# A change to a kernel

A Trainium2 kernel in Tile for eight cores. Each change is traced through the code before it is run; then its result is given, and at the end why.

## The inputs

From the reference program:

~~~python
D_MODEL = 2048
BATCH = 1
SEQ = 512
DEPTH = 1
HEAD_DIM = 128
N_HEADS = D_MODEL // HEAD_DIM
N_FOX_HEADS = N_HEADS // 2
N_NSA_HEADS = N_HEADS - N_FOX_HEADS
NSA_GROUP = 4
NSA_KV_HEADS = N_NSA_HEADS // NSA_GROUP
D_MIX = (N_FOX_HEADS + N_NSA_HEADS) * HEAD_DIM
CMP_BLOCK = 32
CMP_STRIDE = 16
SLC_BLOCK = 64
SLC_TOPK = 16
WINDOW = 512
Q_BLOCK = 128
D_FF = -(-8 * D_MODEL // (3 * 256)) * 256
RMS_EPS = 1e-6
NEG_INF = -1e30
FORCE_SCORE = 1e9
FOX_W = N_FOX_HEADS * HEAD_DIM
NSA_W = N_NSA_HEADS * HEAD_DIM
KV_W = NSA_KV_HEADS * HEAD_DIM
IN_SPLITS = (FOX_W, FOX_W, FOX_W, N_FOX_HEADS, NSA_W, KV_W, KV_W, KV_W, KV_W, KV_W, KV_W, 3 * N_NSA_HEADS)
IN_WIDTH = sum(IN_SPLITS)
kernel_name = "hybrid_fox_nsa_parallel_heads"
_drawn_inputs = setup_float32
def setup_float32(seed: int = 0) -> dict:
    key = jax.random.key(0)
    ks = jax.random.split(key, 20)
    f32 = jnp.float32
    nrm = lambda k, shape, s: jax.random.normal(k, shape, f32) * s
    gain = lambda k, shape: 1.0 + 0.02 * jax.random.normal(k, shape, f32)
    L = DEPTH
    return {
        "x": nrm(ks[0], (BATCH, SEQ, D_MODEL), 1.0),
        "attn_norm": gain(ks[1], (L, D_MODEL)),
        "w_in": nrm(ks[2], (L, D_MODEL, IN_WIDTH), D_MODEL ** -0.5),
        "fox_forget_bias": 3.0 + 0.5 * jax.random.normal(ks[3], (L, N_FOX_HEADS), f32),
        "fox_q_norm": gain(ks[4], (L, HEAD_DIM)),
        "fox_k_norm": gain(ks[5], (L, HEAD_DIM)),
        "nsa_q_norm": gain(ks[6], (L, HEAD_DIM)),
        "cmp_k_norm": gain(ks[7], (L, HEAD_DIM)),
        "slc_k_norm": gain(ks[8], (L, HEAD_DIM)),
        "win_k_norm": gain(ks[9], (L, HEAD_DIM)),
        "cmp_pos_k": nrm(ks[10], (L, CMP_BLOCK, HEAD_DIM), 0.02),
        "cmp_pos_v": nrm(ks[11], (L, CMP_BLOCK, HEAD_DIM), 0.02),
        "cmp_w_k": nrm(ks[12], (L, CMP_BLOCK, HEAD_DIM, HEAD_DIM), (CMP_BLOCK * HEAD_DIM) ** -0.5),
        "cmp_w_v": nrm(ks[13], (L, CMP_BLOCK, HEAD_DIM, HEAD_DIM), (CMP_BLOCK * HEAD_DIM) ** -0.5),
        "w_out": nrm(ks[14], (L, D_MIX, D_MODEL), D_MIX ** -0.5),
        "ffn_norm": gain(ks[15], (L, D_MODEL)),
        "w_gate": nrm(ks[16], (L, D_MODEL, D_FF), D_MODEL ** -0.5),
        "w_up": nrm(ks[17], (L, D_MODEL, D_FF), D_MODEL ** -0.5),
        "w_down": nrm(ks[18], (L, D_FF, D_MODEL), D_FF ** -0.5),
    }
def setup_float32(seed=0):
    import zlib
    import numpy as np
    out = dict(_drawn_inputs(seed))
    spreads = {}
    factors = {'attn_norm': 4.775,
     'fox_q_norm': 8.0,
     'fox_k_norm': 8.0,
     'nsa_q_norm': 8.0,
     'cmp_k_norm': 8.0,
     'slc_k_norm': 8.0,
     'win_k_norm': 8.0,
     'cmp_pos_k': 31.684,
     'cmp_pos_v': 25.34,
     'ffn_norm': 3.953}
    for name, (base, spread) in spreads.items():
        noise = np.random.default_rng([zlib.crc32(name.encode()), seed]).standard_normal(out[name].shape)
        drawn = base * np.exp(spread * noise) if base else spread * noise
        out[name] = __import__('jax').numpy.asarray(drawn.astype(out[name].dtype))
    for name, factor in factors.items():
        out[name] = (out[name] * factor).astype(out[name].dtype)
    return out
def setup_inputs():
    return {k: jnp.asarray(v).astype(jnp.bfloat16) for k, v in setup_float32(0).items()}
~~~

## The kernel

This version passes the check below.

~~~python
import numpy as np
import concourse.bass as bass
from concourse import mybir
BF = mybir.dt.bfloat16
F32 = mybir.dt.float32
F16 = mybir.dt.float16
I32 = mybir.dt.int32
ACT = mybir.ActivationFunctionType
ALU = mybir.AluOpType
AX = mybir.AxisListType
G8 = [list(range(8))]
NEG = -1e30
EPS = 1e-6
SC = 128.0 ** -0.5
NT = 4
def input_shard_spec():
    c8 = ("core_a", "core_b", "hbm")
    return {
        "cmp_pos_k": (None, c8, None),
        "cmp_pos_v": (None, c8, None),
        "cmp_w_k": (None, c8, None, None),
        "cmp_w_v": (None, c8, None, None),
        "w_out": (None, None, c8),
        "w_gate": (None, None, c8),
        "w_up": (None, None, c8),
        "w_down": (None, c8, None),
    }
def kernel(tc, ins, outs):
    nc = tc.nc
    out = outs[0][0]
    x_d = ins["x"][0]
    w_in = ins["w_in"][0].rearrange("(k p) c -> p k c", p=128)
    pid = nc.sync.partition_id()
    pid_v = nc.vector.partition_id()
    grp_v = pid_v // 4
    grp_a = nc.scalar.partition_id() // 4
    tab_np = np.zeros((8, 8), dtype=np.float32)
    tab_np[:, 0] = np.exp2(-np.arange(1, 9))
    tab_np[4:6, 1] = 1.0
    tab_np[6:8, 2] = 1.0
    tab_np[0:4, 3] = 1.0
    tab_np[4:8, 4] = -0.5
    tab_d = nc.inline_tensor(tab_np, name="core_tab")
    with (
        tc.sbuf_pool(name="cst", bufs=1) as cst,
        tc.sbuf_pool(name="wts", bufs=1) as wts,
        tc.sbuf_pool(name="act", bufs=1) as actp,
        tc.sbuf_pool(name="wk", bufs=2) as wk,
        tc.psum_pool(name="ps_mm", bufs=3) as ps_mm,
        tc.psum_pool(name="ps_s", bufs=2) as ps_s,
        tc.psum_pool(name="ps_t", bufs=2) as ps_t,
        tc.psum_pool(name="ps_o", bufs=1) as ps_o,
    ):
        nc.scalar.preload_act_table_set("natural_log_exp_and_others")
        ld = nc.sync.dma_start
        vec = cst.tile([128, 128], BF, name="vec")
        vec2 = cst.tile([128, 128], BF, name="vec2")
        xb = [actp.tile([128, 2048], BF, name=f"xb{t}", tag=f"xb{t}") for t in range(NT)]
        win = {n: wts.tile([128, 16, c], BF, name="win_" + n, tag="win_" + n) for n, c in
               (("kv", 128), ("kh", 68), ("qn", 128), ("kf", 128), ("qf", 128), ("vf", 128))}
        wout = wts.tile([128, 16, 256], BF, name="wout")
        wg = [wts.tile([128, 4, 704], BF, name=f"wg{i}") for i in range(4)]
        wx = wts.tile([128, 16, 128], BF, name="wx")
        wc = wts.tile([128, 2, 4, 128], BF, name="wc")
        xown = actp.tile([128, NT, 256], BF, name="xown")
        tab = cst.tile([128, 8], F32, name="tab")
        slope = tab[:, 0:1]
        fbias = cst.tile([128, 1], BF, name="fbias")
        nc.vector.memset(vec[:], 0.0)
        nc.vector.memset(vec2[:], 0.0)
        ld(out=vec[0:16, :], in_=ins["attn_norm"][0].rearrange("(k p) -> k p", p=128))
        def wpiece(name, c0, off, n, k0=0, k1=16):
            with nc.allow_non_contiguous_dma(reason="narrow gate columns"):
                return ld(out=win[name][:, k0:k1, c0:c0 + n], in_=w_in[:, k0:k1, bass.ds(off, n)])
        lds = []
        def load_x(t):
            lds.append(ld(out=xb[t][:], in_=x_d[t * 128:(t + 1) * 128, :]))
        for t in range(NT):
            load_x(t)
        for k0 in (0, 8):
            lds.append(wpiece("kv", 0, pid * 128 + (pid + 2) // 8 * 256 + 4104, 128, k0, k0 + 8))
        ld(out=tab[:], in_=tab_d[bass.ds(pid, 1), :].partition_broadcast(128))
        for i, n in enumerate(["fox_q_norm", "fox_k_norm", "nsa_q_norm", "cmp_k_norm", "slc_k_norm", "win_k_norm"]):
            ld(out=vec2[16 + i:17 + i, :], in_=ins[n][0:1, :])
        ld(out=vec2[22:24, :], in_=ins["ffn_norm"][0].rearrange("(k p) -> k p", p=128)[bass.ds(pid * 2, 2), :])
        ld(out=vec2[32:36, :], in_=ins["cmp_pos_k"][0])
        ld(out=vec2[36:40, :], in_=ins["cmp_pos_v"][0])
        lds.append(wpiece("kh", 0, pid * 64 + pid // 4 * 256 + 4872, 64))
        wpiece("kh", 64, pid + 3072, 1)
        wpiece("kh", 65, pid * 3 + 5640, 3)
        ld(out=fbias[:], in_=ins["fox_forget_bias"][0:1, bass.ds(pid, 1)].partition_broadcast(128))
        for k0 in (0, 8):
            lds.append(wpiece("qn", 0, pid * 128 + 3080, 128, k0, k0 + 8))
        for n, off in (("kf", 1024), ("qf", 0), ("vf", 2048)):
            for k0 in (0, 8):
                lds.append(wpiece(n, 0, pid * 128 + off, 128, k0, k0 + 8))
                if n == "qf" and k0 == 8:
                    gated = lds[-1]
            if n == "kf":
                for j, nn in enumerate(("cmp_w_k", "cmp_w_v")):
                    lds.append(ld(out=wc[:, j], in_=ins[nn][0].rearrange("l d e -> d l e")))
        lds.append(ld(out=wout[:, 0:8], in_=ins["w_out"][0].rearrange("(k p) c -> p k c", p=128)[:, 0:8]))
        lds.append(ld(out=wout[:, 8:16], in_=ins["w_out"][0].rearrange("(k p) c -> p k c", p=128)[:, 8:16]))
        lds.append(ld(out=xown[:], in_=x_d.rearrange("(t p) c -> p t c", p=128)[:, :, bass.ds(pid * 256, 256)]))
        wg_d = ins["w_gate"][0].rearrange("(k p) c -> p k c", p=128)
        wu_d = ins["w_up"][0].rearrange("(k p) c -> p k c", p=128)
        for i in range(4):
            for j in (0, 2):
                lds.append(ld(out=wg[i][:, j:j + 2], in_=wg_d[:, i * 4 + j:i * 4 + j + 2, :]))
        wu, wdn = [], []
        WU = ("kv", "qn", "kf", "qf")
        WD = ("xT0", "xT1", "xT2", "xT3", "vf", "kh")
        def load_wu(i):
            wu.append(wts.tile([128, 4, 704], BF, name=f"wu{i}", tag="win_" + WU[i]))
            for j in (0, 2):
                lds.append(ld(out=wu[i][:, j:j + 2], in_=wu_d[:, i * 4 + j:i * 4 + j + 2, :]))
        def load_wd(k):
            n_ = 128 if k < 5 else 64
            if k < 4:
                wdn.append(actp.tile([128, 2048], BF, name=f"wdn{k}", tag=WD[k]))
            else:
                wdn.append(wts.tile([128, 2048], BF, name=f"wdn{k}", tag="win_" + WD[k]))
            lds.append(ld(out=wdn[k][0:n_, :], in_=ins["w_down"][0][k * 128:k * 128 + n_, :]))
        def chain_loads():
            for a, b in zip(lds[3:], lds):
                tc.add_manual_dep(a.ins, b.ins.name, mybir.DependencyInfo(mybir.DependencyClass.Sync, mybir.DependencyReason.DATA),
                                  reason="few loads in flight")
        ones = cst.tile([128, 128], F32, name="ones")
        nc.vector.memset(ones[:], 1.0)
        zero = cst.tile([128, 128], F32, name="zero")
        nc.vector.memset(zero[:], 0.0)
        identf = cst.tile([128, 128], F32, name="identf")
        nc.gpsimd.affine_select(out=identf[:], in_=ones[:], compare_op=ALU.is_equal, fill=0.0, base=0,
                                pattern=[[-1, 128]], channel_multiplier=1)
        ident = cst.tile([128, 128], BF, name="ident")
        nc.vector.tensor_copy(ident[:], identf[:])
        ident16 = cst.tile([128, 128], F16, name="ident16")
        nc.vector.tensor_copy(ident16[:], identf[:])
        epst = cst.tile([128, 1], F32, name="epst")
        nc.vector.memset(epst[:], EPS)
        ones_bf = cst.tile([128, 128], BF, name="ones_bf")
        nc.vector.memset(ones_bf[:], 1.0)
        onec = cst.tile([128, 1], F32, name="onec")
        nc.vector.memset(onec[:], 1.0)
        mhalf = cst.tile([128, 1], F32, name="mhalf")
        nc.vector.memset(mhalf[:], -0.5)
        open_sends, turn = [], [0]
        def close_sends():
            while open_sends:
                cc, slot, src = open_sends.pop(0)
                cc.wait_inc(slot, nc.gpsimd.remote_dma_broadcast_local_sem_inc, acquire_for_writing=[src], block_collective=True)
        def exchange(dst, src, repeat=None, rearrange=None):
            stream = "abc"[turn[0] % 3]
            turn[0] += 1
            with tc.collective(replica_groups=G8, shared_outs=[dst], sems=2, stream=stream) as cc:
                recv, done = cc.sems
                inc = cc.remote_dma_broadcast_einops(dst, src, remote_sem=recv, repeat=repeat, rearrange=rearrange, local_sem=done)
                cc.wait_inc(recv, inc, acquire=[dst])
            close_sends()
            open_sends.append((cc, done, src))
        def rstd(dst, ms_in, scale):
            p, n = dst.shape[0], dst.shape[-1]
            tmp = wk.tile([128, 32], F32, name="rs_tmp")
            nc.scalar.activation(tmp[0:p, 0:n], ms_in, ACT.Ln, bias=epst[0:p], scale=scale)
            nc.scalar.activation(dst, tmp[0:p, 0:n], ACT.Exp, scale=-0.5)
        gT = cst.tile([128, 128], F32, name="gT")
        def gains(v, c0, c1):
            gps = ps_t.tile([128, 1024], BF, name="tp")
            nc.tensor.transpose(gps[:, 0:128], v[:], ident[:])
            nc.vector.tensor_copy(gT[:, c0:c1], gps[:, c0:c1])
        xT = [actp.tile([128, 16, 128], F16, name=f"xT{t}", tag=f"xT{t}") for t in range(NT)]
        hxs = {}
        def stats(t):
            hxs[t] = wk.tile([128, 2048], F16, name="hx", tag="hx")
            ssx = wk.tile([128, 2], F32, name="ssx")
            nc.scalar.activation(hxs[t][:], xb[t][:], ACT.Square, accum_out=ssx[:, 0:1])
            rx = wk.tile([128, 1], F32, name="rx")
            rstd(rx[:], ssx[:, 0:1], 1.0 / 2048)
            return rx
        def scale(t, rx):
            nc.vector.tensor_scalar(out=hxs[t][:], in0=xb[t][:], scalar1=rx[:], scalar2=None, op0=ALU.mult)
        def xpose(t, i):
            tp = ps_t.tile([128, 1024], F16, name="tp")
            for j in range(8):
                k = i * 8 + j
                nc.tensor.transpose(tp[:, j * 128:(j + 1) * 128], hxs[t][:, k * 128:(k + 1) * 128], ident16[:])
            return tp
        def xevac(t, i, tp, act=False):
            if act:
                for j in range(8):
                    nc.scalar.mul(xT[t][:, i * 8 + j, :], tp[:, j * 128:(j + 1) * 128], gT[:, i * 8 + j:i * 8 + j + 1])
            else:
                nc.vector.tensor_tensor(out=xT[t][:, i * 8:i * 8 + 8, :], in0=tp[:].rearrange("p (a b) -> p a b", a=8),
                                        in1=gT[:, i * 8:i * 8 + 8].unsqueeze(2).to_broadcast([128, 8, 128]), op=ALU.mult)
        hT = {n: actp.tile([128, 512], F16, name=n + "T") for n in ("qf", "kf", "qn", "ks", "kw")}
        vf = actp.tile([128, NT, 128], F16, name="vf")
        vnsa = actp.tile([128, NT, 2, 128], F16, name="vnsa")
        kvp = actp.tile([128, 512], F16, name="kvp")
        kvall = actp.tile([128, 8, 512], F16, name="kvall")
        khp = actp.tile([128, NT, 64], F16, name="khp")
        khall = actp.tile([128, 8, NT, 64], F16, name="khall", tag="khall")
        fb = actp.tile([128, 512], F32, name="fb")
        z = actp.tile([128, NT, 4], F32, name="z")
        gates = actp.tile([128, NT, 3], F32, name="gates")
        kcT = actp.tile([128, 32], F16, name="kcT")
        vcT = actp.tile([128, 128], F16, name="vcT")
        nc.vector.memset(vcT[:], 0.0)
        vc = actp.tile([128, 128], F16, name="vc")
        pc = actp.tile([128, NT, 128], F16, name="pc")
        nc.vector.memset(pc[:], 0.0)
        oT = [actp.tile([128, 2, 128], F16, name=f"oT{t}") for t in range(NT)]
        x1 = [actp.tile([128, 256], F32, name=f"x1_{t}") for t in range(NT)]
        pay = [actp.tile([128, 258], BF, name=f"pay{t}") for t in range(NT)]
        fin = [actp.tile([128, 256], BF, name=f"fin{t}") for t in range(NT)]
        oall, x1all = {}, {}
        ut = cst.tile([128, 128], F32, name="ut")
        nc.gpsimd.affine_select(out=ut[:], in_=ones[:], compare_op=ALU.is_ge, fill=0.0, base=0,
                                pattern=[[1, 128]], channel_multiplier=-1)
        trib = cst.tile([128, 128], BF, name="trib")
        nc.gpsimd.affine_select(out=trib[:], in_=zero[:], compare_op=ALU.is_ge, fill=NEG, base=0,
                                pattern=[[-1, 128]], channel_multiplier=1)
        kpos = cst.tile([128, 512], F32, name="kpos")
        nc.gpsimd.iota(kpos[:], pattern=[[1, 512]], base=0, channel_multiplier=0, allow_small_or_imprecise_dtypes=True)
        abias = cst.tile([128, 512], F32, name="abias")
        cb0 = cst.tile([128, 32], F32, name="cb0")
        cbias = cst.tile([128, NT, 32], F32, name="cbias")
        gqk = cst.tile([128, 3], F32, name="gqk")
        gkv = cst.tile([128, 3], F32, name="gkv")
        def late_consts():
            gains(vec2, 16, 40)
            nc.vector.tensor_copy(gqk[:], gT[:, 16:19])
            nc.vector.tensor_scalar(out=gqk[:, 0:1], in0=gT[:, 16:17], scalar1=SC, scalar2=None, op0=ALU.mult)
            nc.vector.tensor_scalar(out=gqk[:, 2:3], in0=gT[:, 18:19], scalar1=SC, scalar2=None, op0=ALU.mult)
            nc.vector.scalar_tensor_tensor(out=gkv[:, 0:1], in0=gT[:, 20:21], scalar=tab[:, 1:2], in1=tab[:, 3:4], op0=ALU.mult, op1=ALU.add)
            nc.vector.scalar_tensor_tensor(out=gkv[:, 1:2], in0=gT[:, 21:22], scalar=tab[:, 2:3], in1=gkv[:, 0:1], op0=ALU.mult, op1=ALU.add)
        def bias_consts():
            nc.vector.tensor_scalar(out=abias[:], in0=kpos[:], scalar1=slope, scalar2=None, op0=ALU.mult)
            nc.gpsimd.affine_select(out=abias[:, 384:512], in_=abias[:, 384:512], compare_op=ALU.is_ge, fill=NEG, base=0,
                                    pattern=[[-1, 128]], channel_multiplier=1)
            nc.vector.tensor_scalar(out=cb0[:], in0=kpos[:, 0:32], scalar1=slope, scalar2=16.0, op0=ALU.mult, op1=ALU.mult)
            for t in range(NT):
                nc.gpsimd.affine_select(out=cbias[:, t, :], in_=cb0[:], compare_op=ALU.is_ge, fill=NEG, base=128 * t - 31,
                                        pattern=[[-16, 32]], channel_multiplier=1)
        def piece_t(ps, name, t, c=128, at=None):
            at = t if at is None else at
            for k in range(16):
                nc.tensor.matmul(ps[0:c, at * 128:(at + 1) * 128], lhsT=win[name][:, k, :], rhs=xT[t][:, k, :], start=(k == 0), stop=(k == 15))
        def mm_tile():
            return ps_mm.tile([128, 512], F32, name="mm")
        def sq_of(ps):
            sq = wk.tile([128, 256], BF, name="sq")
            nc.scalar.activation(sq[:], ps[:, 0:256], ACT.Square)
            return sq
        def normed(dst, ps, sq, gain, pw):
            sp = ps_s.tile([128, 512], F32, name="s")
            nc.tensor.matmul(sp[:, 0:256], lhsT=ones_bf[:], rhs=sq[:], start=True, stop=True)
            cf = wk.tile([128, 256], F32, name="cf")
            nc.scalar.activation(cf[:], sp[:, 0:256], ACT.Ln, bias=epst[:], scale=1.0 / 128)
            nc.scalar.activation(cf[:], cf[:], ACT.Exp, scale=pw)
            return nc.vector.scalar_tensor_tensor(out=dst, in0=ps[:, 0:256], scalar=gain, in1=cf[:], op0=ALU.mult, op1=ALU.mult)
        def send_kv_a(psA, sqA):
            normed(kvp[:, 0:256], psA, sqA, gkv[:, 1:2], tab[:, 4:5])
        def send_kv_b(psB, sqB):
            last = normed(kvp[:, 256:512], psB, sqB, gkv[:, 1:2], tab[:, 4:5])
            tc.add_manual_dep(gated.ins, last.ins.name, mybir.DependencyInfo(mybir.DependencyClass.Sync, mybir.DependencyReason.DATA),
                              reason="the key exchange goes first")
            exchange(kvall[:], kvp[:], repeat="R p f -> S p R f")
        def proj_kh(ps):
            kh = wk.tile([68, 512], F32, name="kh", tag="f32s", bufs=3)
            nc.vector.tensor_copy(kh[:], ps[0:68, :])
            tp = ps_s.tile([128, 512], F32, name="s")
            for t in range(NT):
                nc.tensor.transpose(tp[:, t * 68:(t + 1) * 68], kh[:, t * 128:(t + 1) * 128], identf[0:68, 0:68])
            tv = tp[:, 0:272].rearrange("p (t c) -> p t c", t=NT)
            nc.vector.tensor_copy(khp[:], tv[:, :, 0:64])
            nc.vector.tensor_copy(z[:], tv[:, :, 64:68])
            exchange(khall[:], khp[:], repeat="R p t d -> S p R t d")
        def v_copy(ps):
            vT = wk.tile([128, 256], F16, name="vT")
            nc.scalar.copy(vT[:], ps[:, 0:256])
            return vT
        def v_fox(h, vT):
            tp = ps_t.tile([128, 1024], F16, name="tp")
            for t in range(2):
                nc.tensor.transpose(tp[:, t * 128:(t + 1) * 128], vT[:, t * 128:(t + 1) * 128], ident16[:])
            nc.vector.tensor_copy(vf[:, 2 * h:2 * h + 2, :].rearrange("p t d -> p (t d)"), tp[:, 0:256])
        def fox_gate():
            y = wk.tile([128, 4, NT], F32, name="zy")
            nc.vector.tensor_tensor(out=y[:, 0, :], in0=z[:, :, 0], in1=fbias[:].to_broadcast([128, NT]), op=ALU.add)
            nc.scalar.activation(y[:, 1, :], y[:, 0, :], ACT.Abs)
            nc.scalar.activation(y[:, 2, :], y[:, 1, :], ACT.Exp, scale=-1.0)
            nc.scalar.activation(y[:, 3, :], y[:, 2, :], ACT.Ln, bias=onec[:])
            lf = wk.tile([128, NT], F32, name="lf")
            nc.vector.scalar_tensor_tensor(out=lf[:], in0=y[:, 0, :], scalar=0.0, in1=y[:, 3, :], op0=ALU.min, op1=ALU.subtract)
            cps = ps_s.tile([128, 512], F32, name="s")
            for t in range(NT):
                lfb = wk.tile([128, 128], F32, name="lfb")
                nc.vector.tensor_scalar(out=lfb[:], in0=ones[:], scalar1=lf[:, t:t + 1], scalar2=-1.0, op0=ALU.mult, op1=ALU.mult)
                nc.tensor.matmul(cps[:, t * 128:(t + 1) * 128], lhsT=lfb[:], rhs=ut[:], start=True, stop=True)
            nc.vector.tensor_copy(fb[:, 0:128], cps[:, 0:128])
            for t in range(1, NT):
                nc.vector.tensor_scalar(out=fb[:, t * 128:(t + 1) * 128], in0=cps[:, t * 128:(t + 1) * 128],
                                        scalar1=fb[:, t * 128 - 1:t * 128], scalar2=None, op0=ALU.add)
            ge = wk.tile([128, NT, 3], F32, name="ge")
            nc.scalar.activation(ge[:], z[:, :, 1:4], ACT.Exp, scale=-1.0)
            nc.vector.tensor_scalar(out=ge[:], in0=ge[:], scalar1=1.0, scalar2=None, op0=ALU.add)
            nc.vector.reciprocal(gates[:], ge[:])
        def kv_prep():
            kv = kvall[:].rearrange("p (j g) f -> p j g f", g=2)
            nc.vector.tensor_copy(hT["ks"][:], kv[:, 2, bass.ds(grp_v, 1), :].rearrange("p o f -> p (o f)"))
            nc.scalar.copy(hT["kw"][:], kv[:, 3, bass.ds(grp_a, 1), :].rearrange("p o f -> p (o f)"))
        def v_prep():
            kh = khall[:].rearrange("p (i g h) t d -> p i g h t d", i=2, g=2)
            for i in range(2):
                nc.vector.tensor_copy(vnsa[:, :, i, :].rearrange("p t (h d) -> p h t d", h=2),
                                      kh[:, i, bass.ds(grp_v, 1)].rearrange("p o h t d -> p (o h) t d"))
        def compress():
            sel = actp.tile([128, 2, 4, 2, 31], F16, name="sel")
            kflat = kvall[:].rearrange("p r f -> p (r f)")
            cps = ps_o.tile([128, 512], F32, name="o")
            cpay = actp.tile([128, 2, 62], F32, name="cpay")
            for j in range(2):
                for g in range(2):
                    nc.vector.tensor_tensor(out=sel[:, j, :, g, :].rearrange("p i n -> p n i"), in0=kflat[:, bass.ds(pid_v * 4 + 512 * (2 * j + g), 496)].rearrange("p (n s) -> p n s", s=16)[:, :, 0:4],
                                            in1=gT[:, 32 + 4 * j:36 + 4 * j].unsqueeze(1).to_broadcast([128, 31, 4]), op=ALU.add)
            for j in range(2):
                for i in range(4):
                    nc.tensor.matmul(cps[:, j * 64:j * 64 + 62], lhsT=wc[:, j, i, :], rhs=sel[:, j, i].rearrange("p g n -> p (g n)"),
                                     start=(i == 0), stop=(i == 3))
            nc.vector.tensor_copy(cpay[:], cps[:, 0:128].rearrange("p (a b) -> p a b", a=2)[:, :, 0:62])
            return cpay
        call = actp.tile([128, 8, 2, 62], F32, name="call", tag="call")
        def compress_send(cpay):
            exchange(call[:], cpay[:], repeat="R p j n -> S p R j n")
        def compress_norm():
            raw = wk.tile([128, 2, 31], F32, name="craw", bufs=1)
            cv = call[:].rearrange("p r j (g n) -> p j g n r", g=2)
            for j in range(2):
                nc.vector.reduce_sum(raw[:, j, :], cv[:, j, bass.ds(grp_v, 1), :, :].rearrange("p o n r -> p (o n) r"), axis=AX.X)
            sq = wk.tile([128, 31], F32, name="csq", bufs=1)
            nc.vector.tensor_tensor(out=sq[:], in0=raw[:, 0, :], in1=raw[:, 0, :], op=ALU.mult)
            mp = ps_o.tile([128, 512], F32, name="o")
            nc.tensor.matmul(mp[:, 0:31], lhsT=ones[:], rhs=sq[:], start=True, stop=True)
            cr = wk.tile([128, 31], F32, name="crs", bufs=1)
            rstd(cr[:], mp[:, 0:31], 1.0 / 128)
            nc.vector.scalar_tensor_tensor(out=kcT[:, 0:31], in0=raw[:, 0, :], scalar=gT[:, 19:20], in1=cr[:], op0=ALU.mult, op1=ALU.mult)
            nc.vector.tensor_copy(vcT[:, 0:31], raw[:, 1, :])
            tp = ps_t.tile([128, 1024], F16, name="tp")
            nc.tensor.transpose(tp[:, 0:128], vcT[:], ident16[:])
            nc.scalar.copy(vc[:], tp[:, 0:128])
        pTs = {}
        um = {}
        def unit_s(b, t):
            L = 128 * (t + 1)
            qn, kn = {"f": ("qf", "kf"), "s": ("qn", "ks"), "w": ("qn", "kw")}[b]
            S = ps_s.tile([128, 512], F32, name="s")
            nc.tensor.matmul(S[:, 0:L], lhsT=hT[qn][:, t * 128:(t + 1) * 128], rhs=hT[kn][:, 0:L], start=True, stop=(b != "f"))
            if b == "f":
                nc.tensor.matmul(S[:, L - 128:L], lhsT=ident[:], rhs=trib[:], start=False, stop=True)
            bias = fb[:, 0:L] if b == "f" else abias[:, 512 - L:512]
            tb = wk.tile([128, 512], F32, name="sm_t", tag="f32s", bufs=3)
            nm = wk.tile([128, 4], F32, name="sm_n", bufs=4)
            nc.vector.tensor_tensor_reduce(out=tb[:, 0:L], in0=S[:, 0:L], in1=bias, scale=-1.0, scalar=3e38,
                                           op0=ALU.add, op1=ALU.min, accum_out=nm[:, 0:1])
            pe = wk.tile([128, 512], F16, name="sm_p", tag="sm_p", bufs=3)
            nc.scalar.activation(pe[:, 0:L], tb[:, 0:L], ACT.Exp, bias=nm[:, 0:1], scale=-1.0, accum_out=nm[:, 1:2])
            um[b, t] = (nm, pe)
        def unit_p(b, t):
            L = 128 * (t + 1)
            nm, pe = um.pop((b, t))
            nc.vector.reciprocal(nm[:, 2:3], nm[:, 1:2])
            p = wk.tile([128, 512], F16, name="p_hat", tag="p_hat", bufs=3)
            if b == "f":
                nc.vector.tensor_scalar(out=p[:, 0:L], in0=pe[:, 0:L], scalar1=nm[:, 2:3], scalar2=None, op0=ALU.mult)
            else:
                gi = 1 if b == "s" else 2
                nc.vector.tensor_scalar(out=p[:, 0:L], in0=pe[:, 0:L], scalar1=nm[:, 2:3], scalar2=gates[:, t, gi:gi + 1],
                                        op0=ALU.mult, op1=ALU.mult)
            um[b, t] = p
        def unit_t(b, t):
            transposed(um.pop((b, t)), t + 1, (b, t), 0 if b == "s" else 1)
        def transposed(p, nb, key, eng):
            tp = ps_t.tile([128, 1024], F16, name="tp")
            for j in range(nb):
                nc.tensor.transpose(tp[:, j * 128:(j + 1) * 128], p[:, j * 128:(j + 1) * 128], ident16[:])
            pT = actp.tile([128, nb * 128], F16, name="pT_%s_%d" % key)
            if eng == 0:
                nc.vector.tensor_copy(pT[:], tp[:, 0:nb * 128])
            else:
                nc.scalar.copy(pT[:], tp[:, 0:nb * 128])
            pTs[key] = pT
        def attend_cmp(h):
            t0 = 2 * h
            S = ps_s.tile([128, 512], F32, name="s")
            for t in range(2):
                nc.tensor.matmul(S[:, t * 32:t * 32 + 31], lhsT=hT["qn"][:, (t0 + t) * 128:(t0 + t + 1) * 128], rhs=kcT[:, 0:31], start=True, stop=True)
            sb = wk.tile([128, 2, 31], F32, name="c_s")
            nc.vector.tensor_tensor(out=sb[:], in0=S[:, 0:64].rearrange("p (t n) -> p t n", t=2)[:, :, 0:31], in1=cbias[:, t0:t0 + 2, 0:31], op=ALU.add)
            mx = wk.tile([128, 4, 2], F32, name="c_m")
            nc.vector.reduce_max(mx[:, 0, :], sb[:], axis=AX.X)
            nc.vector.tensor_scalar(out=mx[:, 1, :], in0=mx[:, 0, :], scalar1=-1e29, scalar2=None, op0=ALU.max)
            nc.vector.tensor_tensor(out=sb[:], in0=sb[:], in1=mx[:, 1, :].unsqueeze(2).to_broadcast([128, 2, 31]), op=ALU.subtract)
            nc.scalar.activation(sb[:], sb[:], ACT.Exp)
            return sb, mx
        def cmp_probs(h, sb, mx):
            t0 = 2 * h
            nc.vector.reduce_sum(mx[:, 2, :], sb[:], axis=AX.X)
            nc.vector.tensor_scalar(out=mx[:, 2, :], in0=mx[:, 2, :], scalar1=1e-30, scalar2=None, op0=ALU.max)
            nc.vector.reciprocal(mx[:, 3, :], mx[:, 2, :])
            nc.vector.tensor_tensor(out=mx[:, 3, :], in0=mx[:, 3, :], in1=gates[:, t0:t0 + 2, 0], op=ALU.mult)
            nc.vector.tensor_tensor(out=pc[:, t0:t0 + 2, 0:31], in0=sb[:], in1=mx[:, 3, :].unsqueeze(2).to_broadcast([128, 2, 31]), op=ALU.mult)
        def cmp_xpose(h):
            transposed(pc[:, 2 * h:2 * h + 2, :].rearrange("p t n -> p (t n)"), 2, ("c", h), 1)
        def pv(t):
            o = ps_o.tile([128, 512], F32, name="o")
            for j in range(t + 1):
                nc.tensor.matmul(o[:, 0:128], lhsT=vf[:, j, :], rhs=pTs["f", t][:, j * 128:(j + 1) * 128], start=(j == 0), stop=(j == t))
            first = True
            for i, b in enumerate("sw"):
                for j in range(t + 1):
                    nc.tensor.matmul(o[:, 128:256], lhsT=vnsa[:, j, i, :], rhs=pTs[b, t][:, j * 128:(j + 1) * 128], start=first, stop=False)
                    first = False
            nc.tensor.matmul(o[:, 128:256], lhsT=vc[:], rhs=pTs["c", t // 2][:, (t % 2) * 128:(t % 2 + 1) * 128], start=False, stop=True)
            nc.scalar.copy(oT[t][:].rearrange("p b f -> p (b f)"), o[:, 0:256])
            oall[t] = wk.tile([128, 8, 2, 128], F16, name="oall", tag="oall", bufs=2)
            exchange(oall[t][:], oT[t][:], repeat="R p b f -> S p R b f")
        def stage_W(t):
            wp = ps_s.tile([128, 512], F32, name="s")
            n = 0
            for b in range(2):
                for rr in range(8):
                    nc.tensor.matmul(wp[:, 0:256], lhsT=oall[t][:, rr, b, :], rhs=wout[:, b * 8 + rr, :], start=(n == 0), stop=(n == 15))
                    n += 1
            nc.vector.tensor_tensor(out=x1[t][:], in0=wp[:, 0:256], in1=xown[:, t, :], op=ALU.add)
            sq = wk.tile([128, 256], BF, name="sq1")
            st = wk.tile([128, 1], F32, name="st1")
            nc.scalar.activation(sq[:], x1[t][:], ACT.Square, accum_out=st[:])
            nc.vector.tensor_copy(pay[t][:, 256:258].bitcast(F32), st[:])
            xbs[t] = wk.tile([128, 256], BF, name="x1b")
            nc.vector.tensor_copy(xbs[t][:], x1[t][:])
        xbs = {}
        def stage_Wt(t):
            xb = xbs[t]
            tp = ps_t.tile([128, 1024], BF, name="tp")
            for i in range(2):
                nc.tensor.transpose(tp[:, i * 128:(i + 1) * 128], xb[:, i * 128:(i + 1) * 128], ident[:])
            nc.vector.tensor_tensor(out=pay[t][:, 0:256].rearrange("p (a b) -> p a b", a=2),
                                    in0=tp[:, 0:256].rearrange("p (a b) -> p a b", a=2),
                                    in1=gT[:, 22:24].unsqueeze(2).to_broadcast([128, 2, 128]), op=ALU.mult)
            x1all[t] = actp.tile([128, 8, 258], BF, name=f"x1all{t}", tag=f"xb{t}")
            exchange(x1all[t][:].bitcast(I32), pay[t][:].bitcast(I32), repeat="R p f -> S p R f")
        r2s = {}
        def pre(t):
            ms = wk.tile([128, 2], F32, name="ms1")
            st = wk.tile([128, 8], F32, name="st8")
            nc.gpsimd.tensor_copy(st[:], x1all[t][:, :, 256:258].bitcast(F32).rearrange("p r o -> p (r o)"))
            for h in (4, 2, 1):
                nc.gpsimd.tensor_tensor(out=st[:, 0:h], in0=st[:, 0:h], in1=st[:, h:2 * h], op=ALU.add)
            nc.gpsimd.tensor_scalar(out=ms[:, 0:1], in0=st[:, 0:1], scalar1=1.0 / 2048, scalar2=EPS, op0=ALU.mult, op1=ALU.add)
            nc.gpsimd.tensor_tensor(out=ms[:, 1:2], in0=ms[:, 0:1], in1=mhalf[:], op=ALU.pow)
            rb = wk.tile([128, 128], F32, name="rb")
            nc.vector.tensor_scalar(out=rb[:], in0=ones[:], scalar1=ms[:, 1:2], scalar2=None, op0=ALU.mult)
            r2s[t] = rb
        def stage_GU(t, mid=None):
            def mts(ps, w, nm):
                for m in range(nm):
                    for k in range(16):
                        nc.tensor.matmul(ps[:, m * 128:(m + 1) * 128], lhsT=w(k)[:, m * 128:(m + 1) * 128],
                                         rhs=x1all[t][:, k // 2, (k % 2) * 128:(k % 2 + 1) * 128], start=(k == 0), stop=(k == 15))
            hh = wk.tile([128, 6, 128], BF, name="hh")
            pg = mm_tile()
            mts(pg, lambda k: wg[k // 4][:, k % 4, 0:512], 4)
            rp = ps_s.tile([128, 512], F32, name="s")
            nc.tensor.matmul(rp[:, 0:128], lhsT=r2s[t][:], rhs=identf[:], start=True, stop=True)
            r2 = wk.tile([128, 128], F32, name="r2")
            nc.vector.tensor_copy(r2[:], rp[:, 0:128])
            pu = mm_tile()
            mts(pu, lambda k: wu[k // 4][:, k % 4, 0:512], 4)
            px = mm_tile()
            mts(px[:, 0:128], lambda k: wg[k // 4][:, k % 4, 512:640], 1)
            mts(px[:, 128:256], lambda k: wu[k // 4][:, k % 4, 512:640], 1)
            mts(px[:, 256:384], lambda k: wx[:, k, :], 1)
            gs = wk.tile([128, 4, 128], BF, name="gs", tag="sm_p", bufs=3)
            r2b = r2[:].unsqueeze(1).to_broadcast([128, 4, 128])
            nc.vector.tensor_tensor(out=gs[:], in0=pg[:].rearrange("p (a b) -> p a b", a=4), in1=r2b, op=ALU.mult)
            sg = wk.tile([128, 4, 128], BF, name="sg", tag="p_hat", bufs=3)
            nc.scalar.activation(sg[:], gs[:], ACT.Silu)
            us = wk.tile([128, 4, 128], BF, name="us")
            nc.vector.tensor_tensor(out=us[:], in0=pu[:].rearrange("p (a b) -> p a b", a=4), in1=r2b, op=ALU.mult)
            nc.vector.tensor_tensor(out=hh[:, 0:4, :], in0=us[:], in1=sg[:], op=ALU.mult)
            if mid:
                mid()
            xs = wk.tile([128, 3, 128], BF, name="xs")
            nc.vector.tensor_tensor(out=xs[:], in0=px[:, 0:384].rearrange("p (a b) -> p a b", a=3),
                                    in1=r2[:].unsqueeze(1).to_broadcast([128, 3, 128]), op=ALU.mult)
            sx = wk.tile([128, 2, 128], BF, name="sx")
            nc.scalar.activation(sx[:, 0, :], xs[:, 0, :], ACT.Silu)
            nc.scalar.activation(sx[0:64, 1, :], xs[0:64, 2, :], ACT.Silu)
            nc.vector.tensor_tensor(out=hh[:, 4, :], in0=xs[:, 1, :], in1=sx[:, 0, :], op=ALU.mult)
            u5 = wk.tile([64, 128], BF, name="u5")
            nc.vector.tensor_copy(u5[:], xs[64:128, 2, :])
            nc.vector.tensor_tensor(out=hh[0:64, 5, :], in0=u5[:], in1=sx[0:64, 1, :], op=ALU.mult)
            return hh
        def stage_D(t, hh):
            dpay = wk.tile([128, 8, 256], BF, name="dpay", tag="hx")
            drcv = wk.tile([128, 8, 256], BF, name="drcv", tag="oall", bufs=2)
            for c in range(4):
                dp = ps_mm.tile([128, 512], F32, name="mm")
                for k in range(6):
                    np_ = 128 if k < 5 else 64
                    nc.tensor.matmul(dp[:], lhsT=hh[0:np_, k, :], rhs=wdn[k][0:np_, c * 512:(c + 1) * 512], start=(k == 0), stop=(k == 5))
                dst = dpay[:, 2 * c:2 * c + 2, :].rearrange("p a b -> p (a b)")
                if c % 2 == 0:
                    nc.scalar.copy(dst, dp[:])
                else:
                    nc.vector.tensor_copy(dst, dp[:])
            exchange(drcv[:], dpay[:], rearrange="R p S f -> S p R f")
            drs[t] = drcv
        def stage_F(t):
            drcv = drs[t]
            if t == NT - 1:
                rp = ps_o.tile([128, 512], F32, name="o")
                for rr in range(8):
                    nc.tensor.matmul(rp[:, 0:256], lhsT=ident[:], rhs=drcv[:, rr, :], start=(rr == 0), stop=(rr == 7))
                nc.vector.tensor_tensor(out=fin[t][:], in0=rp[:, 0:256], in1=x1[t][:], op=ALU.add)
            else:
                rs = wk.tile([128, 256], F32, name="dsum")
                nc.vector.reduce_sum(rs[:], drcv[:].rearrange("p r f -> p f r"), axis=AX.X)
                nc.vector.tensor_tensor(out=fin[t][:], in0=rs[:], in1=x1[t][:], op=ALU.add)
            oout = actp.tile([128, 8, 256], BF, name="oout", tag=("khall", "kvall")[t % 2])
            exchange(oout[:], fin[t][:], repeat="R p f -> S p R f")
            ld(out=out[t * 128:(t + 1) * 128, :], in_=oout[:].rearrange("p r f -> p (r f)"))
        E = mybir.EngineType
        with tc.manual_schedule(engines={E.PE, E.Activation, E.DVE, E.Pool}):
            gains(vec, 0, 16)
            rx = stats(0)
            scale(0, rx)
            tps = {}
            for t in range(NT):
                for i in range(2):
                    tps[t, i] = xpose(t, i)
                    if t == 2 and i == 1:
                        late_consts()
                        bias_consts()
                        pa, pb, pkh = mm_tile(), mm_tile(), mm_tile()
                        piece_t(pa, "kv", 0)
                        piece_t(pa, "kv", 1)
                    if i == 0 and t + 1 < NT:
                        rx = stats(t + 1)
                    xevac(t, i, tps[t, i], act=(t >= 2 and i == 1))
                    if i == 0 and t + 1 < NT:
                        scale(t + 1, rx)
            sqa = sq_of(pa)
            piece_t(pb, "kv", 2, at=0)
            send_kv_a(pa, sqa)
            piece_t(pb, "kv", 3, at=1)
            sqb = sq_of(pb)
            piece_t(pkh, "kh", 0, 68)
            send_kv_b(pb, sqb)
            for t in range(1, NT):
                piece_t(pkh, "kh", t, 68)
            load_wu(0)
            GAIN = {"qn": gqk[:, 2:3], "kf": gqk[:, 1:2], "qf": gqk[:, 0:1]}
            fillers = [(n, t) for h in range(2) for n in ("qn", "kf", "qf", "vf") for t in (2 * h, 2 * h + 1)]
            pend, cur = [], {}
            def later(n, h, ps):
                if n == "vf":
                    vT = v_copy(ps)
                    pend.append(lambda: v_fox(h, vT))
                else:
                    sq = sq_of(ps)
                    pend.append(lambda: normed(hT[n][:, h * 256:h * 256 + 256], ps, sq, GAIN[n], -0.5))
            def fill():
                n = None
                if fillers:
                    n, t = fillers.pop(0)
                    if t % 2 == 0:
                        cur[n] = mm_tile()
                    piece_t(cur[n], n, t, at=t % 2)
                todo = pend[:]
                del pend[:]
                for f in todo:
                    f()
                if n and t % 2 == 1:
                    later(n, t // 2, cur.pop(n))
                    if n == "vf" and t == 3:
                        for k in range(6):
                            load_wd(k)
                        chain_loads()
                    elif t == 3:
                        load_wu({"qn": 1, "kf": 2, "qf": 3}[n])
            fill()
            proj_kh(pkh)
            fill()
            fill()
            fox_gate()
            fill()
            kv_prep()
            cpay = compress()
            compress_send(cpay)
            units = [(b, t) for h in range(2) for bs in ("sw", "f") for t in (2 * h, 2 * h + 1) for b in bs]
            units.insert(6, None)
            nu = len(units)
            cs = {}
            for i in range(16):
                if i < nu and units[i]:
                    unit_s(*units[i])
                if i == 1:
                    v_prep()
                if 1 <= i <= nu and units[i - 1]:
                    unit_p(*units[i - 1])
                if 2 <= i < nu + 2 and units[i - 2]:
                    unit_t(*units[i - 2])
                fill()
                if i == 4:
                    compress_norm()
                if i == 5:
                    cs[0] = attend_cmp(0)
                if i == 6:
                    cmp_probs(0, *cs[0])
                if i == 7:
                    cmp_xpose(0)
                    pv(0)
                if i == 9:
                    pv(1)
                    cs[1] = attend_cmp(1)
                if i == 10:
                    cmp_probs(1, *cs[1])
                if i == 11:
                    cmp_xpose(1)
                if i == 12:
                    stage_W(0)
                if i == 13:
                    stage_Wt(0)
                if i == 14:
                    pv(2)
                    stage_W(1)
                if i == 15:
                    stage_Wt(1)
                    pre(0)
                    pv(3)
                    pre(1)
            for i in range(4):
                nc.vector.tensor_copy(wx[:, i * 4:i * 4 + 4, 0:64], wg[i][:, :, 640:704])
                nc.vector.tensor_copy(wx[:, i * 4:i * 4 + 4, 64:128], wu[i][:, :, 640:704])
            hs, drs = {}, {}
            hs[0] = stage_GU(0)
            stage_W(2)
            stage_W(3)
            stage_Wt(2)
            pre(2)
            hs[1] = stage_GU(1, mid=lambda: (stage_Wt(3), pre(3)))
            stage_D(0, hs[0])
            hs[2] = stage_GU(2, mid=lambda: stage_F(0))
            stage_D(1, hs[1])
            hs[3] = stage_GU(3, mid=lambda: stage_F(1))
            stage_D(2, hs[2])
            stage_D(3, hs[3])
            stage_F(2)
            stage_F(3)
            close_sends()
~~~

## The check

Each version is built for the chip and then run in the instruction-level simulator with its race detector on. The run must end, and the outputs must be finite and agree with the reference within bounds. A version can fail by a data race, a semaphore race, a deadlock, NaN or inf, wrong values, a read of memory that it has not written, or a refusal by the build. The simulator fills memory that was never written with NaN and refuses most reads of bytes that still belong to an earlier tile. Tile gives a tile its slot at its first write; tiles of one tag take their slots in the order in which the code first writes them, while other ready work may be reordered; a deadlock over slots is found when the kernel is built. The race detector takes semaphore waits and drains, with what follows from them, as order. Queue order serves between TensorE's matmuls and transposes, except in the row-tile case below; on another engine it does not order a compute instruction's write after an earlier compute instruction's read, whatever the distance. It also counts as data races, when nothing orders them, two engines on one PSUM bank and 32-partition quadrant, reads included; two matmuls from different row tiles of one tiling mode into one bank and quadrant; and two Pool instructions in which different Q7 cores both read or both write the same 16 partitions, the cores being counted from each operand's start partition. A wait on an engine's compute instruction covers its earlier compute instructions. Most reads of SBUF or PSUM bytes last written under another tensor's name are refused, padding included.

## Change 1, to the kernel above

~~~diff
--- before.py
+++ after.py
@@ -31,9 +31,6 @@
     x_d = ins["x"][0]
     w_in = ins["w_in"][0].rearrange("(k p) c -> p k c", p=128)
     pid = nc.sync.partition_id()
-    pid_v = nc.vector.partition_id()
-    grp_v = pid_v // 4
-    grp_a = nc.scalar.partition_id() // 4
     tab_np = np.zeros((8, 8), dtype=np.float32)
     tab_np[:, 0] = np.exp2(-np.arange(1, 9))
     tab_np[4:6, 1] = 1.0
@@ -122,7 +119,7 @@
                 wdn.append(wts.tile([128, 2048], BF, name=f"wdn{k}", tag="win_" + WD[k]))
             lds.append(ld(out=wdn[k][0:n_, :], in_=ins["w_down"][0][k * 128:k * 128 + n_, :]))
         def chain_loads():
-            for a, b in zip(lds[3:], lds):
+            for a, b in [(lds[i], lds[i - (3 if i < 14 else 2)]) for i in range(3, len(lds))]:
                 tc.add_manual_dep(a.ins, b.ins.name, mybir.DependencyInfo(mybir.DependencyClass.Sync, mybir.DependencyReason.DATA),
                                   reason="few loads in flight")
         ones = cst.tile([128, 128], F32, name="ones")
@@ -284,6 +281,11 @@
             for t in range(2):
                 nc.tensor.transpose(tp[:, t * 128:(t + 1) * 128], vT[:, t * 128:(t + 1) * 128], ident16[:])
             nc.vector.tensor_copy(vf[:, 2 * h:2 * h + 2, :].rearrange("p t d -> p (t d)"), tp[:, 0:256])
+        def nsa_gates():
+            ge = wk.tile([128, NT, 3], F32, name="ge")
+            nc.scalar.activation(ge[:], z[:, :, 1:4], ACT.Exp, scale=-1.0)
+            nc.vector.tensor_scalar(out=ge[:], in0=ge[:], scalar1=1.0, scalar2=None, op0=ALU.add)
+            nc.vector.reciprocal(gates[:], ge[:])
         def fox_gate():
             y = wk.tile([128, 4, NT], F32, name="zy")
             nc.vector.tensor_tensor(out=y[:, 0, :], in0=z[:, :, 0], in1=fbias[:].to_broadcast([128, NT]), op=ALU.add)
@@ -301,10 +303,6 @@
             for t in range(1, NT):
                 nc.vector.tensor_scalar(out=fb[:, t * 128:(t + 1) * 128], in0=cps[:, t * 128:(t + 1) * 128],
                                         scalar1=fb[:, t * 128 - 1:t * 128], scalar2=None, op0=ALU.add)
-            ge = wk.tile([128, NT, 3], F32, name="ge")
-            nc.scalar.activation(ge[:], z[:, :, 1:4], ACT.Exp, scale=-1.0)
-            nc.vector.tensor_scalar(out=ge[:], in0=ge[:], scalar1=1.0, scalar2=None, op0=ALU.add)
-            nc.vector.reciprocal(gates[:], ge[:])
         def kv_prep():
             kv = kvall[:].rearrange("p (j g) f -> p j g f", g=2)
             nc.vector.tensor_copy(hT["ks"][:], kv[:, 2, bass.ds(grp_v, 1), :].rearrange("p o f -> p (o f)"))
@@ -317,12 +315,14 @@
         def compress():
             sel = actp.tile([128, 2, 4, 2, 31], F16, name="sel")
             kflat = kvall[:].rearrange("p r f -> p (r f)")
-            cps = ps_o.tile([128, 512], F32, name="o")
-            cpay = actp.tile([128, 2, 62], F32, name="cpay")
             for j in range(2):
                 for g in range(2):
                     nc.vector.tensor_tensor(out=sel[:, j, :, g, :].rearrange("p i n -> p n i"), in0=kflat[:, bass.ds(pid_v * 4 + 512 * (2 * j + g), 496)].rearrange("p (n s) -> p n s", s=16)[:, :, 0:4],
                                             in1=gT[:, 32 + 4 * j:36 + 4 * j].unsqueeze(1).to_broadcast([128, 31, 4]), op=ALU.add)
+            return sel
+        def compress_mm(sel):
+            cps = ps_o.tile([128, 512], F32, name="o")
+            cpay = actp.tile([128, 2, 62], F32, name="cpay")
             for j in range(2):
                 for i in range(4):
                     nc.tensor.matmul(cps[:, j * 64:j * 64 + 62], lhsT=wc[:, j, i, :], rhs=sel[:, j, i].rearrange("p g n -> p (g n)"),
@@ -532,6 +532,9 @@
             ld(out=out[t * 128:(t + 1) * 128, :], in_=oout[:].rearrange("p r f -> p (r f)"))
         E = mybir.EngineType
         with tc.manual_schedule(engines={E.PE, E.Activation, E.DVE, E.Pool}):
+            pid_v = nc.vector.partition_id()
+            grp_v = pid_v // 4
+            grp_a = nc.scalar.partition_id() // 4
             gains(vec, 0, 16)
             rx = stats(0)
             scale(0, rx)
@@ -592,12 +595,12 @@
             fill()
             proj_kh(pkh)
             fill()
+            kv_prep()
+            sel = compress()
             fill()
-            fox_gate()
-            fill()
-            kv_prep()
-            cpay = compress()
+            cpay = compress_mm(sel)
             compress_send(cpay)
+            nsa_gates()
             units = [(b, t) for h in range(2) for bs in ("sw", "f") for t in (2 * h, 2 * h + 1) for b in bs]
             units.insert(6, None)
             nu = len(units)
@@ -607,6 +610,8 @@
                     unit_s(*units[i])
                 if i == 1:
                     v_prep()
+                if i == 2:
+                    fox_gate()
                 if 1 <= i <= nu and units[i - 1]:
                     unit_p(*units[i - 1])
                 if 2 <= i < nu + 2 and units[i - 2]:
~~~

### Trace

1. The hunks, in the diff's order.
 - `pid_v`, `grp_v` and `grp_a` leave the head of `kernel`.
 - `chain_loads`: the pairing of `lds` entries changes from a distance of 3 to 3 below index 14 and 2 from there on.
 - `nsa_gates` is new: tag `ge`, reads `z[:, :, 1:4]`, writes `gates`.
 - `fox_gate` loses those same four lines; it keeps tags `zy`, `lf`, `lfb`, one `ps_s` tile of tag `s`, and `fb`.
 - `compress` is split: `compress` fills `sel`; `compress_mm` takes the `ps_o` tile `o` and writes `cpay`.
 - `pid_v`, `grp_v` and `grp_a` reappear as the first lines inside `tc.manual_schedule`.
 - The sequence before the unit loop becomes `fill, proj_kh, fill, kv_prep, compress, fill, compress_mm, compress_send, nsa_gates`.
 - `fox_gate()` is called in the loop at `i == 2`.

2. Are the moved ids bound before use? The readers are `kv_prep`, `v_prep`, `compress` and `compress_norm`, all closures called inside the manual block after the three assignments. Names, engines and values are unchanged: the vector register serves DVE operands, the scalar one the ACT copy of `hT["kw"]`. This closes on the binding preceding every call.

3. Load chain. Counting `lds`: x 0-3, kv 4-5, kh 6, qn 7-8, kf 9-10, wc 11-12, qf 13-14, vf 15-16, wout 17-18, xown 19, wg 20-27, wu 28-35, wd 36-41. First pair: 3 on 0. Around the switch: 13 on 10, 14 on 12, 15 on 13. Last: 41 on 39. Could a cycle arise? Every pair has the later load waiting for an earlier one. Load 14 is `gated`, which also waits for `last`, the second normalised half of `kvp`. That needs x, kv, kh with its gate columns, and the small gain loads, all traced before load 14. No load above 14 feeds it, so the graph stays acyclic. `wc` (11, 12) is also below the gate, so `compress_mm` has its weights.

4. `nsa_gates` and `gates`. `z` is written by `nc.vector.tensor_copy(z[:], tv[:, :, 64:68])` in `proj_kh`, earlier. The first reader of `gates` is `unit_p` at i = 1, for (s,0). `nsa_gates` precedes the loop. ACT reads SBUF and writes `ge`; DVE continues in place; Tile supplies the waits. Closed.

5. `fox_gate` at i = 2. `fb` is first read by `unit_s("f", 0)`. The list `units` is: 0 (s,0), 1 (w,0), 2 (s,1), 3 (w,1), 4 (f,0), 5 (f,1), 6 None, 7 (s,2), 8 (w,2), 9 (s,3), 10 (w,3), 11 (f,2), 12 (f,3). So `fb` is read at i = 4, after it is written at i = 2.
 Slots of tag `s` (two): `unit_s` for unit 2 takes one and its only reader, the `tensor_tensor_reduce`, is already ahead on DVE. `cps` takes the other and is drained by the `fb` lines within the call. `lfb` has two slots and four tiles: the third waits for the first matmul, whose input is already queued. No circular wait.

6. `compress` split. `sel` is returned and handed to `compress_mm`. Between them lies one `fill`, which does not use tag `o`. `cps` and `cpay` are first written in `compress_mm`; shapes are unchanged. `kvall` was received by the exchange in `send_kv_b`, earlier. Closed.

7. The call sequence itself. The old code had four `fill()` calls before the loop: one, then `proj_kh`, then two, then `fox_gate`, then one. The new one has three. Does any consumer depend on the count? Each `fill` pops one entry of `fillers`, and the normalisation of a finished half is queued by `later` and run by the next `fill`, after that fill's own `piece_t`.
 The fillers are qn0, qn1, kf0, kf1, qf0, qf1, vf0, vf1, qn2, qn3, kf2, kf3, qf2, qf3, vf2, vf3.
 Fill 1: qn0. Fill 2: qn1, queues `normed` of `hT["qn"]` columns 0:256. Fill 3: kf0, runs that `normed`. The loop's fill at trip i is therefore fill i + 4.

8. First trips. i = 0: (s,0) reads `hT["qn"][:, 0:128]`, written in fill 3; good. i = 0 fill does kf1; i = 1 runs its `normed`. i = 2 does qf1; i = 3 runs its `normed`. i = 4: (f,0) reads qf and kf columns 0:128, both written. vf1 is at i = 4 and `v_fox(0)` at i = 5, ahead of `pv(0)` at i = 7. The first half holds.

9. Middle trip. i = 5 fill: fill 9, qn2. i = 6 fill: fill 10, qn3, and `later("qn", 1, ...)` queues `normed(hT["qn"][:, 256:512], ...)`. At i = 7 the body opens with `unit_s(*units[i])`, which is (s,2), and only later reaches `fill()`, which is fill 11 and runs that queued `normed`.
 So `nc.tensor.matmul(S[:, 0:L], lhsT=hT[qn][:, t * 128:(t + 1) * 128], ...)` with t = 2 reads `hT["qn"][:, 256:384]` before any instruction writes it.
 Could an earlier line have filled those columns? `hT` tiles get no memset; `hT["qn"]` is written solely by `normed`, 256 columns at a time. With four earlier fills, qn3 fell at i = 5 and its `normed` at i = 6, one trip ahead of the read. The lost fill removes that trip.

10. Would Tile put the write first? PE and DVE are in `manual_schedule`, so the matmul is placed as written, and dependencies follow trace order: the later `normed` becomes a write after that read, not its producer. The bytes have no writer on any schedule. They are 128 columns of fp16 on all 128 partitions, in a tile that already holds its slot through its first half.

11. Remaining trips, briefly. (w,2) at i = 8 comes after the write. kf3 is at i = 8, normalised at i = 9; in time. qf3 is at i = 10, its `normed` at i = 11, but (f,2) is unit 11 and reads `hT["qf"][:, 256:384]` at the top of i = 11: the same fault again. vf3 is at i = 12 and `v_fox(1)` at i = 13, before `pv(2)` at i = 14; in time.

12. Weighing. The id move, the chain, the gates, `fox_gate` and the split all close. The missing fourth fill makes the score matmul of (s,2) read query columns that nothing has yet written, with a second such read at (f,2). It is certain on every schedule and orders no two accesses wrongly by semaphores; no wait is left unmet. The forecast is a failure by a read of never written memory.

Verdict before the run: it reads memory that it has not written, or goes out of bounds (chance of passing: 3 in 100).

### Result

The version read memory that it had not written, or went out of bounds.

~~~text
concourse.bass_interp.WorkerFailure: Worker process crashed during simulation: 1 (exit code 1), 2 (exit code 1), 3 (exit code 1), 4 (exit code 1), 6 (exit code 1), 7 (exit code 1)
Worker 1 raised RuntimeError: Attempt to read data for sbuf tensor qnT_212 (id: 44) accessed memory that's uninitialized
(The other workers' errors are in this exception's `raised`, and on stderr.)
~~~

## Trying a fix

Steps 7, 9 and 11 found it: `qnT_212` in worker 1's RuntimeError is `hT["qn"]`, read by (s,2) at i = 7 before `normed` fills columns 256:512. One more `fill()` before the loop restores four and cures the `hT["qf"]` read too; beside the existing one, the reordering stays.

~~~diff
--- before.py
+++ after.py
@@ -599,4 +599,5 @@
             sel = compress()
             fill()
+            fill()
             cpay = compress_mm(sel)
             compress_send(cpay)
~~~

With four fills ahead, the qn3 half is normalised at i = 6 and read at i = 7, and the qf3 half is normalised at i = 10 and read at i = 11. The kf and vf halves are also early enough. The order in which `mm` tiles are taken stays, and no space is added. What remains is a fault that the crash hid, in the moved `fox_gate`, the moved ids or the load chain; each appears sound, so passing is likely. Chance of passing: 90 in 100.

The patched version passed the check.

The run confirms that four fills before the loop are enough and that the rest of the change passes the check with them; it was not run on a chip. The patch cures the fault: each `normed` now precedes its read. It gives up a little of the reordering, since `compress_mm` and its send now stand behind two fills. Moving the loop's `fill()` ahead of `unit_s` is another place by the code, not run.

## Why change 1 failed

The deciding rule: Tile draws dependencies in the order in which the code writes the instructions, so a read written before its write gets no producer, under the manual schedule or not. Before the change, the fourth fill protected these lines, by running the second-half `normed` of `hT["qn"]` and that of `hT["qf"]` one trip before the first read of its columns; the one of `hT["kf"]` had trips to spare. A chip would be harmed (not run): by the code, the scores for block 2 would be formed from whatever bytes lay there.

The trace in hindsight. The forecast before the first run was right. Step 9 decided it, with step 7's count of the lost fill behind it.

The second fault, named in step 11, is also real in the printed code, but the failing run stopped earlier, so it was not seen. The patched version does not have it: `qf3` is fill 14 at i = 9 there, its `normed` runs at i = 10, and (f,2) stays at index 11.

The patched version keeps the id move, the chain, the gates, `fox_gate` at `i == 2` and the split, and its pass bears out steps 2 to 6 as far as the check reaches.

To carry over. When a change drops or moves a call that advances a queue of deferred work in a loop, recount for every consumer the trip at which its deferred write runs, and whether the read stands before that call within the same trip.
